# A change to a kernel

A Trainium2 kernel in Tile. Each change is traced through the code before it is run; then its result is given, and at the end why.

## The inputs

From the reference program:

~~~python
D_MODEL = 1024
BATCH = 1
SEQ = 512
DEPTH = 2
N_MIXERS = 4
D_FF = 2816
EPS = 1e-6
S5_GROUP = 16
S5_GROUPS = D_MODEL // S5_GROUP
S5_STATE = 64
DT_MIN = 1e-3
DT_MAX = 1e-1
CONV_W = 31
GM_CHUNK = 128
GM_E = 2 * D_MODEL
GM_HEADS = 8
HEAD_DIM = 64
AT_HEADS = D_MODEL // HEAD_DIM
PATTERNS = ((128, 1), (512, 4), (2048, 16))
N_PATTERNS = len(PATTERNS)
BLOCK = 128
NUM_BUCKETS = 32
MAX_DISTANCE = 2048
kernel_name = "hybrid_interleaved_s5_conv_gmlp_dilated_attn"
~~~

The reference program's inputs, by name, type and shape:

~~~text
x: float32 [1, 512, 1024]
norm_pre: float32 [2, 3, 1024]
norm_post: float32 [2, 3, 1024]
ffn_w1: float32 [2, 2, 1024, 2816]
ffn_w3: float32 [2, 2, 1024, 2816]
ffn_w2: float32 [2, 2, 2816, 1024]
rel_bias: float32 [32, 48]
s5_w_in: float32 [1, 1024, 1024]
s5_a_re: float32 [1, 64, 64]
s5_a_im: float32 [1, 64, 64]
s5_log_dt: float32 [1, 64]
s5_b_re: float32 [1, 64, 64, 16]
s5_b_im: float32 [1, 64, 64, 16]
s5_c_re: float32 [1, 64, 16, 64]
s5_c_im: float32 [1, 64, 16, 64]
s5_d: float32 [1, 1024]
s5_w_glu: float32 [1, 1024, 1024]
s5_b_glu: float32 [1, 1024]
s5_w_out: float32 [1, 1024, 1024]
cv_w_in: float32 [1, 1024, 2048]
cv_b_in: float32 [1, 2048]
cv_dw: float32 [1, 31, 1024]
cv_dw_b: float32 [1, 1024]
cv_ln_g: float32 [1, 1024]
cv_ln_b: float32 [1, 1024]
cv_w_out: float32 [1, 1024, 1024]
cv_b_out: float32 [1, 1024]
gm_w_in: float32 [0, 1024, 4096]
gm_b_in: float32 [0, 4096]
gm_ln_g: float32 [0, 2048]
gm_ln_b: float32 [0, 2048]
gm_w_s: float32 [0, 8, 128, 128]
gm_b_s: float32 [0, 8, 128]
gm_w_out: float32 [0, 2048, 1024]
gm_b_out: float32 [0, 1024]
at_w_qkv: float32 [0, 1024, 9216]
at_w_out: float32 [0, 1024, 1024]
~~~

## The kernel

This version passes the check below. Parts that the changes do not touch are left out, as marked.

~~~python
from contextlib import ExitStack
import concourse.bass as bass
import concourse.tile as tile
from concourse import mybir
from concourse._compat import with_exitstack
F32 = mybir.dt.float32
F32R = mybir.dt.float32r
AF = mybir.ActivationFunctionType
ALU = mybir.AluOpType
P = 128
T = 512
NK = 8
NF = 22
EPS_SUM = 1024e-6
V_PRE, V_POST, V_BGLU, V_CBIN, V_DWB, V_LNG, V_LNB, V_CBOUT, V_DW = 0, 48, 96, 104, 120, 128, 136, 144, 152
CONV_W = 31
ND = 9
C_METHOD = "DGDGTTTX"
X_TAPS = 20
BUD_D = (5, 9, 9, 9, 18, 18)
BUD_G = (7, 7, 7, 7, 12, 12)
@with_exitstack
def trunk(ctx: ExitStack, tc: tile.TileContext, h, plan):
    nc = tc.nc
    PE, ACT, DVE, POOL = nc.tensor, nc.scalar, nc.vector, nc.gpsimd
    ctx.enter_context(tc.manual_schedule())
    cpool = ctx.enter_context(tc.tile_pool(name="cpool", bufs=1))
    pages = ctx.enter_context(tc.tile_pool(name="pages", bufs=39))
    rawp = ctx.enter_context(tc.tile_pool(name="rawp", bufs=3))
    statp = ctx.enter_context(tc.tile_pool(name="statp", bufs=2))
    tmpp = ctx.enter_context(tc.tile_pool(name="tmpp", bufs=5))
    psp = ctx.enter_context(tc.tile_pool(name="psp", bufs=8, space=bass.MemoryType.PSUM))
    count = [0]
    def nm(s):
        count[0] += 1
        return f"{s}{count[0]}"
    def page(dt=F32R):
        return pages.tile([P, 2, T], dt, tag="pg", name=nm("pg"))
    def flat(v):
        return v.rearrange("p a b -> p (a b)")
    def tmp():
        return tmpp.tile([P, T], F32, tag="tmp", name=nm("tmp"))
    def psum():
        return psp.tile([P, T], F32, tag="ps", name=nm("ps"))
    x = cpool.tile([P, NK, T], F32, name="x")
    vec = cpool.tile([P, h["vec"].shape[1]], F32, name="vec")
    gsc = cpool.tile([P, 96], F32, name="gsc")
    ones = cpool.tile([P, P], F32, name="ones")
    eps = cpool.tile([P, 1], F32, name="eps")
    lng = cpool.tile([P, 8], F32, name="lng")
    units = [h[name][i] for name, i in plan["units"]]
    NU = len(units)
    raws, halves = {}, {}
    ptr = {"dma": 0, "split": 0}
    lo_engine = [DVE]
    def w_dma(n):
        while ptr["dma"] <= min(n, NU - 1):
            r = rawp.tile([P, 1024], F32, tag="raw", name=nm("raw"))
            nc.sync.dma_start(out=r, in_=units[ptr["dma"]])
            raws[ptr["dma"]] = r
            ptr["dma"] += 1
    def want(n):
        while ptr["split"] <= min(n, NU - 1):
            u = ptr["split"]
            w_dma(u)
            r = raws.pop(u)
            hi, lo = page(), page()
            hv, lv = hi.rearrange("p a b -> p (a b)"), lo.rearrange("p a b -> p (a b)")
            ACT.copy(hv, r)
            lo_engine[0].tensor_tensor(lv, r, hv.bitcast(F32), op=ALU.subtract)
            halves[u] = tuple(v.rearrange("p (k m) -> p k m", m=P) for v in (hv, lv))
            ptr["split"] += 1
            w_dma(u + 3)
    def mm3(out, u, s, xh, xl, start, stop):
        hi, lo = halves[u]
        PE.matmul(out, lhsT=hi[:, s, :], rhs=xh, start=start, stop=False)
        PE.matmul(out, lhsT=hi[:, s, :], rhs=xl, start=False, stop=False)
        PE.matmul(out, lhsT=lo[:, s, :], rhs=xh, start=False, stop=stop)
    def stat(acc):
        ps = psum()
        PE.matmul(ps[:, : acc.shape[1]], lhsT=ones, rhs=acc, start=True, stop=True)
        return ps[:, : acc.shape[1]]
    def rsqrt_steps(ps, y):
        n = y.shape[1]
        y0, u = tmp()[:, :n], tmp()[:, :n]
        ACT.activation(y0, ps, AF.Abs_reciprocal_sqrt, bias=eps)
        return [
            lambda: DVE.scalar_tensor_tensor(u, y0, -0.5, y0, op0=ALU.mult, op1=ALU.mult),
            lambda: DVE.scalar_tensor_tensor(u, ps, EPS_SUM, u, op0=ALU.add, op1=ALU.mult),
            lambda: DVE.scalar_tensor_tensor(y, u, 1.5, y0, op0=ALU.add, op1=ALU.mult),
        ]
    def rsqrt(ps, y):
        for f in rsqrt_steps(ps, y):
            f()
    def stat_tile():
        return statp.tile([P, T], F32, tag="acc", name=nm("acc"))
    def y_tile():
        return statp.tile([P, T], F32, tag="y", name=nm("y"))
    bg = {q: [] for q in "DEKTQP"}
    def pump(q, n=1):
        while n and bg[q]:
            if next(bg[q][0], StopIteration) is StopIteration:
                bg[q].pop(0)
            else:
                n -= 1
    def flush():
        while any(bg.values()):
            for q in "DEQKTP":
                pump(q)
    FULL = slice(0, T)
    HALVES = (slice(0, T // 2), slice(T // 2, T))
    def split_hi(k, cs, xn, pre, acc2):
        ACT.activation(xn[k][:, 0, cs], x[:, k, cs], AF.Copy, scale=gsc[:, pre + k : pre + k + 1])
        if k == 0:
            ACT.activation(acc2[:, cs], x[:, k, cs], AF.Square)
        else:
            sq = tmp()
            ACT.activation(sq[:, cs], x[:, k, cs], AF.Square)
            POOL.tensor_tensor(acc2[:, cs], acc2[:, cs], sq[:, cs], op=ALU.add)
    def split_lo(k, cs, xn, pre):
        g = gsc[:, pre + k : pre + k + 1]
        DVE.scalar_tensor_tensor(
            xn[k][:, 1, cs], x[:, k, cs], g, xn[k][:, 0, cs].bitcast(F32), op0=ALU.mult, op1=ALU.subtract
        )
    def entry_step(k, cs, xn, u0, ps4, outs=range(4)):
        for j in outs:
            mm3(ps4[j][:, cs], u0 + j, k, xn[k][:, 0, cs], xn[k][:, 1, cs], k == 0, k == NK - 1)
    def start(pre):
        xn = [page() for _ in range(NK)]
        acc2 = stat_tile()
        ps4 = [psum() for _ in range(4)]
        want(1)
        for k in range(NK):
# ... lines 134 to 142 left out
    def entry_norm(e):
        ps = stat(e["acc2"])
        e["y"] = y_tile()
        rsqrt(ps, e["y"])
    def proj(u0, nk, rhs, post, nl, pre, xn, bias=None, lead=None):
        acc, acc2 = stat_tile(), stat_tile()
        hp = [page(F32) for _ in range(4)]
        hs = [hp[m // 2][:, m % 2, :] for m in range(NK)]
        un = u0 + nk
        def unit(m, k):
            return u0 + (m * nk + k) // 8, (m * nk + k) % 8
        def product(m, k, ps, cs):
            u, s = unit(m, k)
            mm3(ps, u, s, rhs[k][:, 0, cs], rhs[k][:, 1, cs], k == 0, k == nk - 1)
        def evac(m, ps, cs):
            b = 0.0 if bias is None else bias[:, m : m + 1]
            if m == 0:
                ACT.activation(acc[:, cs], ps, AF.Square, bias=b)
            else:
                sq = tmp()
                ACT.activation(sq[:, cs], ps, AF.Square, bias=b)
                DVE.tensor_tensor(acc[:, cs], acc[:, cs], sq[:, cs], op=ALU.add)
        def copy(m, ps, cs):
            if bias is None:
                DVE.tensor_copy(hs[m][:, cs], ps)
            else:
                DVE.tensor_scalar(hs[m][:, cs], ps, bias[:, m : m + 1], None, op0=ALU.add)
        if lead is not None:
            want(unit(3, nk - 1)[0])
            ps4 = [psum() for _ in range(4)]
            for s in range(2 * nk + 2):
                ck = lead(s)
                if ck:
                    for m in range(4):
                        product(m, ck[1], ps4[m][:, ck[0]], ck[0])
            want(unit(4, nk - 1)[0])
            for m in range(4):
                evac(m, ps4[m], FULL)
                copy(m, ps4[m], FULL)
        pend = None
        for m in range(0 if lead is None else 4, NK - nl):
            ps = psum()
            for k in range(nk):
                if k == 0 or unit(m, k)[1] == 0:
                    want(min(unit(m, k)[0] + 2, un - 1))
                product(m, k, ps, FULL)
                if k == 1 and pend:
                    evac(*pend)
                    copy(*pend)
# ... lines 192 to 197 left out
        want(un - 1)
        if pre is not None:
            want(un + 2)
        ACT.preload_act_table(AF.Abs_reciprocal_sqrt)
        last = range(NK - nl, NK)
        A, B = HALVES
        n = T // 2
        y = y_tile()
        for m in last:
            ps = psum()[:, :n]
            for k in range(nk):
                product(m, k, ps, A)
            evac(m, ps, A)
            copy(m, ps, A)
        psb = {}
        for i, (m, k) in enumerate((m, k) for m in last for k in range(nk)):
            if i == 8:
                sa = stat(acc[:, A])
                if pre is not None:
                    want(un + 3)
                rsqrt(sa, y[:, A])
            if k == 0:
                psb[m] = psum()[:, :n]
            product(m, k, psb[m], B)
            if k == nk - 1 and m != NK - 1:
                evac(m, psb[m], B)
                copy(m, psb[m], B)
        pb = psb[NK - 1]
        todo = [(cs, k) for cs in HALVES for k in range(NK)]
        ps4 = [psum() for _ in range(4)] if pre is not None else None
        ts = {}
        def scaled(cs, k):
            ts[cs.start, k] = t = tmp()
            DVE.tensor_tensor(t[:, cs], hs[k][:, cs], y[:, cs], op=ALU.mult)
        def added(cs, k):
            t = ts.pop((cs.start, k))
            DVE.scalar_tensor_tensor(
                x[:, k, cs], t[:, cs], gsc[:, post + k : post + k + 1], x[:, k, cs], op0=ALU.mult, op1=ALU.add
            )
            if pre is not None:
                split_hi(k, cs, xn, pre, acc2)
            else:
                (nc.sync, nc.scalar)[k % 2].dma_start(out=h["out"][:, k, cs], in_=x[:, k, cs])
        side = []
        for s in range(len(todo) + 2):
            if s < len(todo):
                scaled(*todo[s])
            if side:
                side.pop(0)()
            if 1 <= s <= len(todo):
                added(*todo[s - 1])
            if s >= 2 and pre is not None:
                cs, k = todo[s - 2]
                split_lo(k, cs, xn, pre)
# ... lines 252 to 255 left out
            if s == 4:
                sb = stat(acc[:, B])
                side = rsqrt_steps(sb, y[:, B])
        return {"xn": xn, "ps": ps4, "acc2": acc2, "u": un} if pre is not None else None
    def ffn(e, post, pre, new_xn=None):
        u0, xn = e["u"], e["xn"]
        g = []
        def evac(m, pa, pb):
            y = e["y"]
            a, b = tmp(), tmp()
            DVE.tensor_tensor(a, pa, y, op=ALU.mult)
            ACT.activation(a, a, AF.Silu)
            DVE.tensor_tensor(b, pb, y, op=ALU.mult)
            DVE.tensor_tensor(a, a, b, op=ALU.mult)
            t = page()
            ACT.copy(t[:, 0, :], a)
            DVE.tensor_tensor(t[:, 1, :], a, t[:, 0, :].bitcast(F32), op=ALU.subtract)
            g.append(t)
        pend = None
        for m in range(2, NF):
            pump("Q")
            pa, pb = psum(), psum()
            for j, ps in enumerate((pa, pb)):
                want(u0 + 2 * m + j)
                for k in range(NK):
                    mm3(ps, u0 + 2 * m + j, k, xn[k][:, 0, :], xn[k][:, 1, :], k == 0, k == NK - 1)
                    if m == 2 and j == 0 and k == 4:
                        entry_norm(e)
                    if j == 1 and k == 3:
                        pump("K")
            if m == 2:
# ... lines 287 to 296 left out
            pump("Q", 1 + m % 2)
            lo_engine[0] = POOL if bg["D"] and not bg["E"] else DVE
        evac(*pend)
        return proj(u0 + 2 * NF, NF, g, post, 1, pre, g[:NK])
    if any(k == "s5" for k, _ in plan["subs"]):
        drp = ctx.enter_context(tc.tile_pool(name="drp", bufs=1, space=bass.MemoryType.DRAM))
        tab_d = drp.tile([8, P, 3584], F32, name="tab_d")
        f_d = drp.tile([256, P], F32, name="f_d")
        u_d = drp.tile([8, P, T], F32, name="u_d")
        y_d = drp.tile([8, P, T], F32, name="y_d")
        m4 = cpool.tile([P, 32], F32, name="m4")
    def s5_params(tb, F):
        scr = [page(F32).rearrange("p a (b n) -> p (a b) n", n=32) for _ in range(2)]
        ident = tmp()[:, :P]
        prm = tmp()[:, :96]
        nc.sync.dma_start(out=prm, in_=h["s5p"])
        nc.sync.dma_start(out=ident, in_=h["ident"])
        ar, ai, ldt = (prm[:, 32 * i : 32 * i + 32] for i in range(3))
        free = [s[:, j, :] for s in scr for j in range(32)]
        def new():
            return free.pop()
        def tt(a, b, op, o=None):
            o = new() if o is None else o
            DVE.tensor_tensor(o, a, b, op=op)
            return o
        def ts(a, c, op, c2=None, op2=None, o=None):
            o = new() if o is None else o
            if op2 is None:
                DVE.tensor_scalar(o, a, c, None, op0=op)
            else:
                DVE.tensor_scalar(o, a, c, c2, op0=op, op1=op2)
            return o
        def stt(a, c, b, op, op2, o=None):
            o = new() if o is None else o
            DVE.scalar_tensor_tensor(o, a, c, b, op0=op, op1=op2)
            return o
        M, A, S = ALU.mult, ALU.add, ALU.subtract
        MAGIC = 12582912.0
        def rnd(v):
            ts(v, MAGIC, A, o=v)
            return ts(v, MAGIC, S, o=v)
        def give(*vs):
            free.extend(vs)
        def exp(v, o):
            c = ts(v, -104.0, ALU.max, 89.0, ALU.min)
# ... lines 342 to 392 left out
        def cmul(a, b, o):
            t1, t2 = tt(a[0], b[0], M), tt(a[1], b[1], M)
            t3, t4 = tt(a[0], b[1], M), tt(a[1], b[0], M)
            tt(t1, t2, S, o=o[0])
            tt(t3, t4, A, o=o[1])
            give(t1, t2, t3, t4)
            return o
# ... lines 400 to 403 left out
        tt(dt, ai, M, o=v)
        cs, sn = new(), new()
# ... lines 406 to 421 left out
        tt(mag, cs, M, o=a1[0])
        tt(mag, sn, M, o=a1[1])
# ... lines 424 to 428 left out
        tt(mag, mag, M, o=mag)
        tt(mag, mag, M, o=m4)
# ... lines 431 to 433 left out
        tt(den, t2, A, o=den)
        DVE.reciprocal(den, den)
        f = (new(), new())
        tt(nr, ar, M, o=f[0])
        tt(a1[1], ai, M, o=t2)
        tt(f[0], t2, A, o=f[0])
        tt(a1[1], ar, M, o=f[1])
        tt(nr, ai, M, o=t2)
        tt(f[1], t2, S, o=f[1])
        tt(f[0], den, M, o=f[0])
        tt(f[1], den, M, o=f[1])
# ... lines 445 to 452 left out
        yield
        ft = tmp()[:, :256].rearrange("p (a c) -> p a c", a=2)
        for a in range(2):
            ps = psum()
            PE.transpose(ps[:, :P], F[:, a * P : a * P + P], ident)
            DVE.tensor_copy(ft[:, a, :], ps[:, :P])
        nc.sync.dma_start(out=f_d.rearrange("(a r) c -> r a c", a=2), in_=ft)
        yield
    def s5_turn(tb):
        H = page(F32).rearrange("p r (q c) -> p r q c", c=16)
# ... lines 463 to 473 left out
        for i in range(8):
            E = page(F32).rearrange("p r (q c) -> p r q c", q=4)
# ... lines 476 to 488 left out
    def s5_in():
        M, A, S = ALU.mult, ALU.add, ALU.subtract
        def load(i):
            bt, fb = page(F32), page(F32)
            nc.sync.dma_start(out=flat(bt), in_=h["s5b"][i, :, :1024])
            for t in range(4):
                src = f_d[t * 64 + i * 8 : t * 64 + i * 8 + 8, :].rearrange("r c -> (r c)")
                nc.sync.dma_start(out=flat(fb)[32 * t : 32 * t + 32, :], in_=src.partition_broadcast(32))
            return bt, fb
# ... lines 498 to 510 left out
    def s5_ops(tb, F):
        M, A, S = ALU.mult, ALU.add, ALU.subtract
        Fv = F.rearrange("p (t i r q) -> p t i r q", t=4, i=8, r=2)
        quads = lambda z: z.rearrange("p (q k g) -> p q k g", q=4, k=4)
        def load(i):
            cb = page(F32)
            nc.sync.dma_start(out=flat(cb)[:, :640], in_=h["s5b"][i, :, 1024:])
            return flat(cb)[:, :640].rearrange("p (n q g) -> p n q g", n=5, q=4)
        def kernels(i, v, qm, bx, ps):
            for q in range(4):
                for r in range(2):
                    PE.matmul(
                        ps[:, q * P : q * P + P],
                        lhsT=bx[:, r, q * P : q * P + P],
                        rhs=qm[:, r, q].rearrange("p k g -> p (k g)"),
                        start=r == 0,
                        stop=r == 1,
                    )
            bg["T"].append(toeplitz(i, v, bx, ps))
            yield
        def toeplitz(i, v, bx, ps):
            mm = bx[:, 0, :]
            DVE.memset(mm, 0.0)
            mv, pv = quads(mm), quads(ps)
            for t in range(4):
                s = slice(32 * t, 32 * t + 32)
                DVE.tensor_copy(mv[s, :, t:4, :], pv[s, :, 0 : 4 - t, :])
                DVE.tensor_tensor(mv[s, :, t, :], mv[s, :, t, :], v[s, 4], op=A)
            nc.sync.dma_start(out=tab_d[i, :, 3072:3584], in_=mm)
            yield
        nxt = load(0)
        for i in range(8):
            v, nxt = nxt, load(i + 1) if i < 7 else None
            qm, wk = page(F32).rearrange("p r (q k g) -> p r q k g", q=4, k=4), flat(page(F32))
            w, w2 = wk[:, :T], tmp()
            q4 = wk[:, T : T + 256].rearrange("p (r q g) -> p r q g", r=2, q=4)
            bb = wk[:, T + 256 :].rearrange("p (r q g) -> p r q g", r=2, q=4)
            pows = {n: tb[n][:, 4 * i : 4 * i + 4, :] for n in ("ar", "ai", "nar", "nai")}
            for r, (n0, n1) in enumerate((("ar", "nai"), ("nai", "nar"))):
                for o, ks in ((qm[:, r], slice(0, 4)), (q4[:, r].unsqueeze(2), slice(4, 5))):
                    nk = ks.stop - ks.start
                    t = (w, w2)[r][:, : 128 * nk].rearrange("p (q k g) -> p q k g", q=4, k=nk)
                    c0, c1 = (v[:, j].unsqueeze(2).to_broadcast([P, 4, nk, 32]) for j in (0, 1))
                    w0, w1 = (pows[n][:, :, ks].unsqueeze(3).to_broadcast([P, 4, nk, 32]) for n in (n0, n1))
                    eng = (DVE, POOL)[r]
                    eng.tensor_tensor(o, c0, w0, op=M)
# ... lines 557 to 574 left out
            for r in range(2):
                ACT.copy(quads(bx[:, r]), bb[:, r].unsqueeze(2).to_broadcast([P, 4, 4, 32]))
            bg["K"].append(kernels(i, v, qm, bx, psum()))
            yield
    def s5_prep():
        def params():
            p0, p1 = (flat(page(F32)) for _ in range(2))
            F, tb = p0[:, 640:896], {}
            for j, n in enumerate(("ar", "ai", "nar", "nai")):
                tb[n] = p0[:, 160 * j : 160 * j + 160].rearrange("p (q k) -> p q k", k=5)
            for j, n in enumerate(("er", "ei")):
                tb[n] = p1[:, 224 * j : 224 * j + 224].rearrange("p (j q) -> p j q", j=7)
            tb["turn"] = lambda: bg["E"].append(s5_turn(tb))
            yield from s5_params(tb, F)
            bg["Q"].append(s5_ops(tb, F))
            bg["P"].append(s5_in())
        bg["D"].append(params())
    def s5(e, post, pre):
        u0, xn = e["u"], e["xn"]
        M, A, D = ALU.mult, ALU.add, ALU.subtract
        tabs, wk, st, yf, yhl = {}, {}, {}, {}, {}
        yfp = [None] * 4
        quad = lambda v: v.rearrange("p (q c) -> p q c", q=4)
        def load(i, parts):
            if i > 7:
                return
            for a in parts:
                v = page(F32)
                n = 512 if a == 3 else 1024
                nc.sync.dma_start(out=flat(v)[:, :n], in_=tab_d[i, :, 1024 * a : 1024 * a + n])
                tabs.setdefault(i, {})[a] = v.rearrange("p r (q s) -> p r q s", q=4)
        def stack(i):
            if i > 7:
                return
            u, mu = tmp(), tabs[i][3]
            DVE.tensor_tensor(u, banks.pop(i), e["y"], op=M)
            nc.sync.dma_start(out=u_d[i], in_=u)
            src = u_d[i].rearrange("(q f) (t c) -> t f q c", q=4, t=4)
            for t in range(4):
                nc.sync.dma_start(out=mu[32 * t : 32 * t + 32, 1], in_=src[t])
        def inputs(i):
            p, mu = tabs[i][0], tabs[i][3]
            wk[i] = [quad(psum()) for _ in range(2)]
            for r, b in enumerate(wk[i]):
                for j in range(4):
                    PE.matmul(b[:, j, :], lhsT=p[:, r, j, :], rhs=mu[:, 1, j, :], start=True, stop=True)
        def turn(i):
            b0, b1 = wk[i]
            c, s = tabs[i][2][:, 0], tabs[i][2][:, 1]
            X, Y = (page(F32).rearrange("p r (q c) -> p r q c", q=4) for _ in range(2))
# ... lines 625 to 629 left out
            POOL.tensor_tensor(X[:, 1], X[:, 1], Y[:, 1], op=D)
            cf = tmp()
            POOL.memset(quad(cf)[:, :, 0:1], 0.0)
            ACT.copy(quad(cf)[:, :, 1:], m4[:, 4 * i : 4 * i + 4].unsqueeze(2).to_broadcast([P, 4, P - 1]))
            wk[i] = X, Y, cf
        def scan(i):
# ... lines 636 to 642 left out
            S = page(F32).rearrange("p r (q c) -> p r q c", q=4)
# ... lines 644 to 647 left out
        def back(i):
            X, Y, cf = wk.pop(i)
            S = st[i]
            n = P - 1
            c, s = (tabs[i][2][:, r, :, :n] for r in range(2))
            DVE.tensor_tensor(S[:, 1, :, 1:], Y[:, 0, :, :n], s, op=M)
            POOL.tensor_tensor(S[:, 1, :, 1:], S[:, 1, :, 1:], Y[:, 1, :, :n], op=A)
            DVE.tensor_tensor(X[:, 0, :, :n], Y[:, 0, :, :n], c, op=M)
            DVE.tensor_tensor(S[:, 0, :, 1:], X[:, 0, :, :n], X[:, 1, :, :n], op=D)
        def outputs(i):
            p, q, E, mu = (tabs[i][a] for a in range(4))
            del tabs[i]
            S = st.pop(i)
            ps = psum()
            for j in range(4):
                o = ps[:, j * P : j * P + P]
                PE.matmul(o, lhsT=mu[:, 0, j, :], rhs=mu[:, 1, j, :], start=True, stop=False)
                PE.matmul(o, lhsT=q[:, 0, j, :], rhs=S[:, 0, j, :], start=False, stop=False)
                PE.matmul(o, lhsT=q[:, 1, j, :], rhs=S[:, 1, j, :], start=False, stop=True)
            ys = tmp()
            ACT.activation(ys, ps, AF.Gelu_apprx_tanh)
            dst = y_d[i].rearrange("(q f) (t c) -> t f q c", q=4, t=4)
# ... lines 670 to 675 left out
        def parts(i):
            if i < 0:
                return
            t = page()
            ACT.copy(t[:, 0, :], yf[i])
            DVE.tensor_tensor(t[:, 1, :], yf[i], t[:, 0, :].bitcast(F32), op=D)
            yhl[i] = t
        banks = {j: e["ps"][j] for j in range(4)}
        def win(j, norm=False):
            want(u0 + j + 1)
            banks[j] = psum()
            for k in range(NK):
                mm3(banks[j], u0 + j, k, xn[k][:, 0, :], xn[k][:, 1, :], k == 0, k == NK - 1)
                if norm and k == 4:
                    entry_norm(e)
        g0 = u0 + 8
        g4 = []
        def glu_step(k):
            if k < 0:
                return
            if k == 0:
                g4.extend(psum() for _ in range(4))
            for j in range(4):
                mm3(g4[j], g0 + j, k, yhl[k][:, 0, :], yhl[k][:, 1, :], k == 0, k == NK - 1)
# ... lines 700 to 722 left out
            load(i, (1,))
            load(i + 3, (3,))
            stack(i + 3)
            back(i - 1)
            scan(i)
            if i == 2:
                want(g0 + 3)
            glu_step(i - 3)
            outputs(i - 1)
        parts(5)
        back(7)
        glu_step(5)
        outputs(7)
        parts(6)
        glu_step(6)
        parts(7)
        glu_step(7)
        ACT.preload_act_table(AF.Sigmoid)
        z = []
        def gate(j, ps):
            sg = tmp()
            ACT.activation(sg, ps, AF.Sigmoid, bias=vec[:, V_BGLU + j : V_BGLU + j + 1])
            DVE.tensor_tensor(sg, sg, yf[j], op=M)
            t = page()
            ACT.copy(t[:, 0, :], sg)
            DVE.tensor_tensor(t[:, 1, :], sg, t[:, 0, :].bitcast(F32), op=D)
            z.append(t)
        want(g0 + 4)
        for j in range(4):
            gate(j, g4[j])
        for j in range(4, 8):
            want(g0 + j + 1)
            ps = psum()
            for k in range(NK):
                mm3(ps, g0 + j, k, yhl[k][:, 0, :], yhl[k][:, 1, :], k == 0, k == NK - 1)
            gate(j, ps)
        return proj(u0 + 16, NK, z, post, 2, pre, [page() for _ in range(NK)])
    if any(k == "conv" for k, _ in plan["subs"]):
        drc = ctx.enter_context(tc.tile_pool(name="drc", bufs=1, space=bass.MemoryType.DRAM))
        z_d = drc.tile([8, P, T], F32, name="z_d")
        c_d = drc.tile([8, P, T], F32, name="c_d")
    def conv(e, post, pre):
        u0, xn = e["u"], e["xn"]
        M, A, S = ALU.mult, ALU.add, ALU.subtract
        nat = lambda v: v.rearrange("p (c t) -> p t c", t=4)
        per = lambda v: v.rearrange("p (t c) -> p t c", t=4)
        quad = lambda v: v.rearrange("p (q c) -> p q c", q=4)
        cp = [page(F32) for _ in range(4)]
        cs = [cp[i // 2][:, i % 2, :] for i in range(NK)]
        sums, kp = page(F32), page(F32)
        s1, s2, nk = sums[:, 0, :], sums[:, 1, :], kp[:, 0, :]
        zs, ops = {}, {}
        queue = {"D": [], "G": []}
        fin = []
        def dw(i, w):
            return vec[:, V_DW + 31 * i + w : V_DW + 31 * i + w + 1]
        def gate(i, pa, pb):
            y = e["y"]
            a, b = tmp(), tmp()
            DVE.tensor_tensor(b, pb, y, op=M)
            ACT.activation(b, b, AF.Sigmoid, bias=vec[:, V_CBIN + 8 + i : V_CBIN + 9 + i])
            DVE.tensor_tensor(a, pa, y, op=M)
            bi = vec[:, V_CBIN + i : V_CBIN + i + 1]
            if C_METHOD[i] == "T":
                DVE.scalar_tensor_tensor(a, a, bi, b, op0=A, op1=M)
                nc.sync.dma_start(out=z_d[i], in_=a)
                z = pages.tile([P, 4, P + 8], F32, tag="pg", name=nm("pg"))
                POOL.memset(z[:, :, 0:8], 0.0)
                src = z_d[i].rearrange("(q f) (t c) -> t f q c", q=4, t=4)
                for t in range(4):
                    nc.sync.dma_start(out=z[32 * t : 32 * t + 32, :, 8:], in_=src[t])
                zs[i] = z
                return
            z = flat(page(F32))
            POOL.memset(z[:, 0:32], 0.0)
            DVE.scalar_tensor_tensor(nat(z[:, 32:544]), per(a), bi, per(b), op0=A, op1=M)
            n = {"D": CONV_W, "G": 0, "X": X_TAPS}[C_METHOD[i]]
            fp = flat(page(F32)) if n else None
            f = [fp[:, :T], fp[:, T:]] if n else None
            if n:
                queue["D"].append(taps_dve(i, z, n, f))
            if n < CONV_W:
                queue["G"].append(taps_pool(i, z, n, f))
        def total(i, a, b, eng):
            eng.tensor_tensor(per(cs[i]), nat(a), nat(b), op=A)
            fin.append(lambda: shifted(i))
        def taps_dve(i, z, n, acc):
            last = n < CONV_W
            for w in range(n):
                v = z[:, 2 + w : 2 + w + T]
                a = acc[w % 2]
                if w == 0 and last:
                    DVE.scalar_tensor_tensor(nat(a), nat(v), dw(i, w), per(nk), op0=M, op1=A)
                elif w == 0:
                    DVE.tensor_scalar(a, v, dw(i, w), None, op0=M)
                elif w == 1:
                    DVE.tensor_scalar(a, v, dw(i, w), vec[:, V_DWB + i : V_DWB + i + 1], op0=M, op1=A)
                else:
                    DVE.scalar_tensor_tensor(a, v, dw(i, w), a, op0=M, op1=A)
                yield
            if last:
                DVE.tensor_tensor(acc[0], acc[0], acc[1], op=A)
            else:
                total(i, acc[0], acc[1], DVE)
            yield
        def taps_pool(i, z, n, part):
            gp, hp = flat(page(F32)), flat(page(F32))
            acc, free = gp[:, :T], [gp[:, T:], hp[:, :T], hp[:, T:]]
            for w in range(n, CONV_W):
                v = z[:, 2 + w : 2 + w + T]
                if w == n:
                    b = vec[:, V_DWB + i : V_DWB + i + 1] if n == 0 else 0.0
                    ACT.activation(acc, v, AF.Identity, scale=dw(i, w), bias=b)
                else:
                    a = free[w % 3]
                    ACT.activation(a, v, AF.Copy, scale=dw(i, w))
                    if w < CONV_W - 1 or n:
                        POOL.tensor_tensor(acc, acc, a, op=A)
                    else:
                        total(i, acc, a, POOL)
                yield
            if n:
                fin.append(lambda: total(i, acc, part[0], DVE))
        def shifted(i):
            if i == 0:
                ps = psum()
                PE.matmul(ps, lhsT=ones, rhs=cs[0], start=True, stop=True)
                ACT.activation(nk, ps, AF.Copy, scale=-1.0 / P)
                fin.append(lambda: sums_of(0))
            else:
                sums_of(i)
        seen = []
        def sums_of(i):
            if C_METHOD[i] == "T":
                DVE.scalar_tensor_tensor(cs[i], cs[i], vec[:, V_DWB + i : V_DWB + i + 1], nk, op0=A, op1=A)
            elif C_METHOD[i] != "X":
                DVE.tensor_tensor(cs[i], cs[i], nk, op=A)
            if not seen:
                ACT.activation(s2, cs[i], AF.Square)
            else:
                sq = tmp()
                ACT.activation(sq, cs[i], AF.Square)
                DVE.tensor_tensor(s1, cs[seen[0]] if len(seen) == 1 else s1, cs[i], op=A)
                DVE.tensor_tensor(s2, s2, sq, op=A)
            seen.append(i)
        def operators(i):
            t = C_METHOD[:i].count("T")
            op = []
            for a in range(5):
                v = flat(page(F32))
                n = min(1024, 4 * ND * P - 1024 * a)
                nc.sync.dma_start(out=v[:, :n], in_=h["toep"][t, :, 1024 * a : 1024 * a + n])
                op += [v[:, P * d : P * d + P] for d in range(n // P)]
            ops[i] = op
        def banded(i):
            z, op = zs.pop(i), ops.pop(i)
            ps = psum()
            for q in range(4):
                for d in range(ND):
                    PE.matmul(
                        ps[:, q * P : q * P + P],
                        lhsT=op[ND * q + d],
                        rhs=z[:, q, 8 - d : 8 - d + P],
                        start=d == 0,
                        stop=d == ND - 1,
                    )
            c = tmp()
            ACT.copy(c, ps)
            dst = c_d[i].rearrange("(q f) (t c) -> t f q c", q=4, t=4)
            for t in range(4):
                nc.sync.dma_start(out=dst[t], in_=quad(c[32 * t : 32 * t + 32, :]))
            nc.sync.dma_start(out=cs[i], in_=c_d[i])
            fin.append(lambda: shifted(i))
        def step(kind, n):
            while n and queue[kind]:
                if next(queue[kind][0], StopIteration) is StopIteration:
                    queue[kind].pop(0)
                else:
                    n -= 1
        def finish():
            now, fin[:] = list(fin), []
            for f in now:
                f()
        tt = [i for i in range(NK) if C_METHOD[i] == "T"]
        pend = None
        want(u0 + 7)
        for i in range(2, NK):
            want(u0 + 2 * i + 1)
            pa, pb = psum(), psum()
            for j, ps in enumerate((pa, pb)):
                for k in range(NK):
                    mm3(ps, u0 + 2 * i + j, k, xn[k][:, 0, :], xn[k][:, 1, :], k == 0, k == NK - 1)
                    if i == 2 and j == 0 and k == 4:
                        entry_norm(e)
            want(u0 + 2 * i + 3)
            if i == 2:
                ACT.preload_act_table(AF.Sigmoid)
                for n in range(2):
                    gate(n, e["ps"][2 * n], e["ps"][2 * n + 1])
            else:
                gate(*pend)
            pend = i, pa, pb
            if i in tt:
                operators(i)
            finish()
            step("D", BUD_D[i - 2])
            step("G", BUD_G[i - 2])
            if i - 2 in tt:
                banded(i - 2)
        gate(*pend)
        want(u0 + 16 + 3)
        for i in (6, 7):
            if i in tt:
                banded(i)
        while queue["D"] or queue["G"]:
            step("D", 2)
            step("G", 1)
        while fin:
            finish()
        ACT.preload_act_table(AF.Abs_reciprocal_sqrt)
        p1, p2 = stat(s1), stat(s2)
        q, v, y0, w = tmp(), tmp(), tmp(), tmp()
        yp = page(F32)
        y, my = yp[:, 0, :], yp[:, 1, :]
        for cs_ in HALVES:
            ACT.activation(q[:, cs_], p1[:, cs_], AF.Square, scale=1.0 / 32)
            DVE.tensor_tensor(v[:, cs_], p2[:, cs_], q[:, cs_], op=S)
            ACT.activation(y0[:, cs_], v[:, cs_], AF.Abs_reciprocal_sqrt, bias=eps)
        ACT.preload_act_table(AF.Silu)
        def newton(c):
            return [
                lambda: DVE.scalar_tensor_tensor(w[:, c], y0[:, c], -0.5, y0[:, c], op0=M, op1=M),
                lambda: DVE.scalar_tensor_tensor(w[:, c], v[:, c], EPS_SUM, w[:, c], op0=A, op1=M),
                lambda: DVE.scalar_tensor_tensor(y[:, c], w[:, c], 1.5, y0[:, c], op0=A, op1=M),
                lambda: DVE.scalar_tensor_tensor(my[:, c], p1[:, c], 1.0 / 1024, y[:, c], op0=M, op1=M),
            ]
        for f in newton(HALVES[0]):
            f()
        side = newton(HALVES[1])
        rhs = [page() for _ in range(NK)]
        todo = [(c, k) for c in HALVES for k in range(NK)]
        def lead(s):
            if s < len(todo):
                c, k = todo[s]
                DVE.tensor_tensor(cs[k][:, c], cs[k][:, c], y[:, c], op=M)
                if side:
                    side.pop(0)()
                DVE.tensor_tensor(cs[k][:, c], cs[k][:, c], my[:, c], op=S)
                ACT.activation(
                    cs[k][:, c], cs[k][:, c], AF.Silu, scale=lng[:, k : k + 1], bias=vec[:, V_LNB + k : V_LNB + k + 1]
                )
                ACT.copy(rhs[k][:, 0, c], cs[k][:, c])
            if s >= 2:
                c, k = todo[s - 2]
                DVE.tensor_tensor(rhs[k][:, 1, c], cs[k][:, c], rhs[k][:, 0, c].bitcast(F32), op=S)
                return c, k
        return proj(
            u0 + 16, NK, rhs, post, 2, pre, [page() for _ in range(NK)], bias=vec[:, V_CBOUT : V_CBOUT + 8], lead=lead
        )
    nc.scalar.dma_start(out=vec, in_=h["vec"])
    for k in range(NK):
        nc.sync.dma_start(out=x[:, k, :], in_=h["x"][:, k, :])
        if k == 0:
            w_dma(1)
    w_dma(2)
    DVE.memset(ones, 1.0)
    DVE.memset(eps, EPS_SUM)
    for i, (lay, sub) in enumerate([(a, b) for a in range(2) for b in range(3)]):
        DVE.tensor_scalar(gsc[:, i * 8 : i * 8 + 8], vec[:, V_PRE + i * 8 : V_PRE + i * 8 + 8], 32.0, None, op0=ALU.mult)
        f = 32.0 if sub == 1 else 16.0
# ... lines 993 to 1002 left out
    for i, (kind, idx) in enumerate(subs):
        pre = subs[i + 1][1] * 8 if i + 1 < len(subs) else None
        post = 48 + idx * 8
        if kind == "ffn":
            e = ffn(e, post, pre)
        elif kind == "s5":
            e = s5(e, post, pre)
        else:
            e = conv(e, post, pre)
def lay_out(inputs, subs):
# ... lines 1013 to 1015 left out
    def cols(v):
        return v.reshape(-1, P).T
    def square(w):
        return np.ascontiguousarray(w.reshape(-1, P, w.shape[1] // P, P).transpose(2, 1, 0, 3)).reshape(-1, P, 1024)
    for kind, idx in subs:
        i, s = divmod(idx, 3)
        if kind == "ffn":
            j = s // 2
            w13 = np.stack([square(a["ffn_w1"][i, j]), square(a["ffn_w3"][i, j])], 1).reshape(44, P, 1024)
            w2 = a["ffn_w2"][i, j].reshape(NF, P, NK, P).transpose(2, 0, 1, 3).reshape(22, 8, P, P)
            h[f"w13_{idx}"] = w13
            h[f"w2_{idx}"] = np.ascontiguousarray(w2.transpose(0, 2, 1, 3)).reshape(22, P, 1024)
            units += [(f"w13_{idx}", n) for n in range(44)] + [(f"w2_{idx}", n) for n in range(22)]
        elif kind == "s5":
            for n in ("w_in", "w_glu", "w_out"):
                h["s5_" + n] = square(a["s5_" + n][0])
                units += [("s5_" + n, m) for m in range(8)]
            two = lambda v: v[0].reshape(32, 2, 64).transpose(1, 2, 0).reshape(P, 32)
            dt = np.broadcast_to(a["s5_log_dt"][:, :, None], (1, 64, 64))
            h["s5p"] = np.concatenate([two(a["s5_a_re"]), two(a["s5_a_im"]), two(dt)], 1)
            nat = np.zeros((5, 2, 64, 32, 2, 16), np.float32)
            bt = np.zeros((2, 4, 2, 16, 32, 2, 64), np.float32)
            dd = a["s5_d"][0].reshape(32, 2, 16)
            d = np.zeros((4, 2, 16, 32, 2, 16), np.float32)
            for r, n in enumerate(("re", "im")):
                b = a["s5_b_" + n][0].reshape(32, 2, 64, 16)
                c = a["s5_c_" + n][0].reshape(32, 2, 16, 64)
                for g in range(2):
                    nat[r, g, :, :, g, :] = c[:, g].transpose(2, 0, 1)
                    nat[2 + r, g, :, :, g, :] = b[:, g].transpose(1, 0, 2)
                    bt[r, :, g, :, :, g, :] = b[:, g].transpose(2, 0, 1)[None]
            for g in range(2):
                for k in range(16):
                    d[:, g, k, :, g, k] = dd[:, g, k][None]
            nat = nat.reshape(5, P, 8, 128)
            nat[4] = d.reshape(P, 8, 128)
            bt = bt.reshape(2, P, 8, 512)
            h["s5b"] = np.concatenate(
                [bt.transpose(2, 1, 0, 3).reshape(8, P, 1024), nat.transpose(2, 1, 0, 3).reshape(8, P, 640)], 2
            )
            h["ident"] = np.eye(P, dtype=np.float32)
        else:
            w = square(a["cv_w_in"][0]).reshape(2, 8, P, 1024)
            h["cv_w_in"] = np.ascontiguousarray(w.transpose(1, 0, 2, 3)).reshape(16, P, 1024)
            h["cv_w_out"] = square(a["cv_w_out"][0])
            units += [("cv_w_in", m) for m in range(16)] + [("cv_w_out", m) for m in range(8)]
            toep = np.zeros((NK, 4, 32, 4, ND, 4, 32), np.float32)
            taps = a["cv_dw"][0].reshape(CONV_W, NK, 4, 32)
            f = np.arange(32)
            for dl in range(ND):
                for t in range(4):
                    for t2 in range(4):
                        w = 30 - (4 * dl + t2 - t)
                        if 0 <= w < CONV_W:
                            toep[:, t, f, :, dl, t2, f] = taps[w].transpose(2, 0, 1)
            toep = toep.reshape(NK, P, 4 * ND * P)
            h["toep"] = toep[[i for i in range(NK) if C_METHOD[i] == "T"]]
    parts = [cols(a["norm_pre"].reshape(-1)), cols(a["norm_post"].reshape(-1))]
    parts += [cols(a[n][0]) for n in ("s5_b_glu", "cv_b_in", "cv_dw_b", "cv_ln_g", "cv_ln_b", "cv_b_out")]
    parts.append(a["cv_dw"][0].reshape(CONV_W, NK, P).transpose(2, 1, 0).reshape(P, NK * CONV_W))
    h["vec"] = np.ascontiguousarray(np.concatenate(parts, 1))
    xt = a["x"][0].reshape(T // 4, 4, NK, P).transpose(3, 2, 1, 0)
    h["x"] = np.ascontiguousarray(xt).reshape(P, NK, T)
    return h, {"units": units, "subs": subs}
SUBS = [("ffn", 0), ("s5", 1), ("ffn", 2), ("ffn", 3), ("conv", 4), ("ffn", 5)]
def kernel(**inputs):
    import numpy as np
    import concourse.bacc as bacc
    from concourse.bass_utils import run_bass_kernel_spmd
    arrays, plan = lay_out(inputs, SUBS)
    nc = bacc.Bacc("TRN2", target_bir_lowering=False, num_devices=1)
    h = {n: nc.dram_tensor(n, v.shape, mybir.dt.from_np(v.dtype), kind="ExternalInput").ap() for n, v in arrays.items()}
    h["out"] = nc.dram_tensor("out", (P, NK, T), F32, kind="ExternalOutput").ap()
    with tile.TileContext(nc) as tc:
        trunk(tc, h, plan)
    r = run_bass_kernel_spmd(nc, [arrays], core_ids=[0])
    o = r.results[0]["out"].reshape(P, NK, 4, T // 4).transpose(3, 2, 1, 0)
    return np.ascontiguousarray(o).reshape(1, T, 1024)
~~~

## The check

Each version is built for the chip and then run in the instruction-level simulator with its race detector on. The run must end, and the outputs must be finite and agree with the reference within bounds. A version can fail by a data race, a semaphore race, a deadlock, NaN or inf, wrong values, a read of memory that it has not written, or a refusal by the build. The simulator fills memory that was never written with NaN and refuses most reads of bytes that still belong to an earlier tile. Tile gives a tile its slot at its first write; tiles of one tag take their slots in the order in which the code first writes them, while other ready work may be reordered; a deadlock over slots is found when the kernel is built.

## Change 1, to the kernel above

~~~diff
--- before.py
+++ after.py
@@ -15,10 +15,9 @@
 V_PRE, V_POST, V_BGLU, V_CBIN, V_DWB, V_LNG, V_LNB, V_CBOUT, V_DW = 0, 48, 96, 104, 120, 128, 136, 144, 152
 CONV_W = 31
 ND = 9
-C_METHOD = "DGDGTTTX"
-X_TAPS = 20
-BUD_D = (5, 9, 9, 9, 18, 18)
-BUD_G = (7, 7, 7, 7, 12, 12)
+C_TAPS = (31, 0, 16, None, None, None, None, 20)
+BUD_D = (6, 9, 9, 16, 16, 16)
+BUD_G = (7, 7, 7, 13, 13, 13)
 @with_exitstack
 def trunk(ctx: ExitStack, tc: tile.TileContext, h, plan):
     nc = tc.nc
@@ -769,8 +768,7 @@
         quad = lambda v: v.rearrange("p (q c) -> p q c", q=4)
         cp = [page(F32) for _ in range(4)]
         cs = [cp[i // 2][:, i % 2, :] for i in range(NK)]
-        sums, kp = page(F32), page(F32)
-        s1, s2, nk = sums[:, 0, :], sums[:, 1, :], kp[:, 0, :]
+        nk = stat_tile()
         zs, ops = {}, {}
         queue = {"D": [], "G": []}
         fin = []
@@ -783,7 +781,7 @@
             ACT.activation(b, b, AF.Sigmoid, bias=vec[:, V_CBIN + 8 + i : V_CBIN + 9 + i])
             DVE.tensor_tensor(a, pa, y, op=M)
             bi = vec[:, V_CBIN + i : V_CBIN + i + 1]
-            if C_METHOD[i] == "T":
+            if C_TAPS[i] is None:
                 DVE.scalar_tensor_tensor(a, a, bi, b, op0=A, op1=M)
                 nc.sync.dma_start(out=z_d[i], in_=a)
                 z = pages.tile([P, 4, P + 8], F32, tag="pg", name=nm("pg"))
@@ -796,7 +794,7 @@
             z = flat(page(F32))
             POOL.memset(z[:, 0:32], 0.0)
             DVE.scalar_tensor_tensor(nat(z[:, 32:544]), per(a), bi, per(b), op0=A, op1=M)
-            n = {"D": CONV_W, "G": 0, "X": X_TAPS}[C_METHOD[i]]
+            n = C_TAPS[i]
             fp = flat(page(F32)) if n else None
             f = [fp[:, :T], fp[:, T:]] if n else None
             if n:
@@ -807,11 +805,10 @@
             eng.tensor_tensor(per(cs[i]), nat(a), nat(b), op=A)
             fin.append(lambda: shifted(i))
         def taps_dve(i, z, n, acc):
-            last = n < CONV_W
             for w in range(n):
                 v = z[:, 2 + w : 2 + w + T]
                 a = acc[w % 2]
-                if w == 0 and last:
+                if w == 0 and i == NK - 1:
                     DVE.scalar_tensor_tensor(nat(a), nat(v), dw(i, w), per(nk), op0=M, op1=A)
                 elif w == 0:
                     DVE.tensor_scalar(a, v, dw(i, w), None, op0=M)
@@ -820,7 +817,7 @@
                 else:
                     DVE.scalar_tensor_tensor(a, v, dw(i, w), a, op0=M, op1=A)
                 yield
-            if last:
+            if n < CONV_W:
                 DVE.tensor_tensor(acc[0], acc[0], acc[1], op=A)
             else:
                 total(i, acc[0], acc[1], DVE)
@@ -853,20 +850,24 @@
                 sums_of(i)
         seen = []
         def sums_of(i):
-            if C_METHOD[i] == "T":
+            if C_TAPS[i] is None:
                 DVE.scalar_tensor_tensor(cs[i], cs[i], vec[:, V_DWB + i : V_DWB + i + 1], nk, op0=A, op1=A)
-            elif C_METHOD[i] != "X":
+            elif i < NK - 1:
                 DVE.tensor_tensor(cs[i], cs[i], nk, op=A)
-            if not seen:
-                ACT.activation(s2, cs[i], AF.Square)
-            else:
-                sq = tmp()
-                ACT.activation(sq, cs[i], AF.Square)
-                DVE.tensor_tensor(s1, cs[seen[0]] if len(seen) == 1 else s1, cs[i], op=A)
-                DVE.tensor_tensor(s2, s2, sq, op=A)
-            seen.append(i)
+            sq = tmp()
+            ACT.activation(sq, cs[i], AF.Square)
+            seen.append((cs[i], sq))
+        def add_sums():
+            if not ps12:
+                ps12.extend((psum(), psum()))
+            while seen:
+                first, last = not added, len(added) == NK - 1
+                for ps, v in zip(ps12, seen.pop(0)):
+                    PE.matmul(ps, lhsT=ones, rhs=v, start=first, stop=last)
+                added.append(0)
+        ps12, added = [], []
         def operators(i):
-            t = C_METHOD[:i].count("T")
+            t = C_TAPS[:i].count(None)
             op = []
             for a in range(5):
                 v = flat(page(F32))
@@ -903,9 +904,10 @@
             now, fin[:] = list(fin), []
             for f in now:
                 f()
-        tt = [i for i in range(NK) if C_METHOD[i] == "T"]
+        banks = [i for i in range(NK) if C_TAPS[i] is None]
         pend = None
         want(u0 + 7)
+        operators(banks[0])
         for i in range(2, NK):
             want(u0 + 2 * i + 1)
             pa, pb = psum(), psum()
@@ -922,25 +924,26 @@
             else:
                 gate(*pend)
             pend = i, pa, pb
-            if i in tt:
-                operators(i)
             finish()
             step("D", BUD_D[i - 2])
             step("G", BUD_G[i - 2])
-            if i - 2 in tt:
-                banded(i - 2)
+            if i - 1 in banks:
+                banded(i - 1)
+                if i < NK - 1:
+                    operators(i)
         gate(*pend)
         want(u0 + 16 + 3)
-        for i in (6, 7):
-            if i in tt:
-                banded(i)
         while queue["D"] or queue["G"]:
             step("D", 2)
             step("G", 1)
+            if len(added) < 5:
+                finish()
+                add_sums()
         while fin:
             finish()
+            add_sums()
         ACT.preload_act_table(AF.Abs_reciprocal_sqrt)
-        p1, p2 = stat(s1), stat(s2)
+        p1, p2 = ps12
         q, v, y0, w = tmp(), tmp(), tmp(), tmp()
         yp = page(F32)
         y, my = yp[:, 0, :], yp[:, 1, :]
@@ -1069,7 +1072,7 @@
                         if 0 <= w < CONV_W:
                             toep[:, t, f, :, dl, t2, f] = taps[w].transpose(2, 0, 1)
             toep = toep.reshape(NK, P, 4 * ND * P)
-            h["toep"] = toep[[i for i in range(NK) if C_METHOD[i] == "T"]]
+            h["toep"] = toep[[i for i in range(NK) if C_TAPS[i] is None]]
     parts = [cols(a["norm_pre"].reshape(-1)), cols(a["norm_post"].reshape(-1))]
     parts += [cols(a[n][0]) for n in ("s5_b_glu", "cv_b_in", "cv_dw_b", "cv_ln_g", "cv_ln_b", "cv_b_out")]
     parts.append(a["cv_dw"][0].reshape(CONV_W, NK, P).transpose(2, 1, 0).reshape(P, NK * CONV_W))
~~~

### Trace

1. The diff, hunk by hunk.
 - `C_TAPS` replaces `C_METHOD` and `X_TAPS`: tile 0 has 31 DVE taps, tile 1 none, tile 2 has 16, tiles 3 to 6 go to the PE and tile 7 has 20. `BUD_D` and `BUD_G` change.
 - `nk = stat_tile()` replaces page storage (tag "acc", two slots). `s1` and `s2` go.
 - `gate` tests `C_TAPS[i] is None` and takes `n = C_TAPS[i]`.
 - `taps_dve`: the `nk` seed applies only at `i == NK - 1`; the final add applies at `n < CONV_W`.
 - `sums_of`: squares go to `tmp()` tiles kept in `seen`. The new `add_sums` runs ones-matmuls into two "ps" tiles, `ps12`.
 - `operators` counts `None`. `banks` is [3, 4, 5, 6], with `operators(3)` before the loop, then `banded(i-1)` and `operators(i)` inside it.
 - The tail loops call `finish` and `add_sums`; `p1, p2 = ps12`. `h["toep"]` now has four tiles.

2. Do the operator tables match? `toep[[3,4,5,6]]` gives indices 0 to 3, and `C_TAPS[:i].count(None)` gives 0, 1, 2, 3 for i = 3 to 6. Five pieces of up to 1024 columns cover 4·9·128 = 4608. Closed.

3. Does every `banded` find its operands? At i=4, `gate(*pend)` runs with pend = 3, so `zs[3]` exists; `operators(3)` ran before the loop. `banded(3)` runs, then `operators(4)`. At i=5 `gate(4)` precedes `banded(4)`. At i=7 `banded(6)` follows `gate(6)`, with `operators(6)` issued at i=6; `i < NK - 1` stops an `operators(7)`. Closed.

4. Tap bias for tile 2: `taps_dve` adds `V_DWB` at w=1 and `taps_pool` takes 0.0 because n is 16, so the bias enters once. Its `sums_of` adds `nk` once. Tile 7 receives `nk` through `per(nk)` at w=0 and is skipped by `elif i < NK - 1`. The arithmetic is consistent.

5. When does tile 0 finish? `taps_dve(0)` needs 31 `next` calls for taps and a 32nd that runs `total`. With `BUD_D` = (6, 9, 9, 16, 16, 16): i=2 reaches 6, i=3 reaches 15, i=4 reaches 24. At i=5 the eighth of 16 calls is the 32nd and runs `total(0, ...)`, which appends `shifted(0)` to `fin`. The remaining 8 go to tile 2. The earlier `BUD_D` reached 32 at i=5 too.

6. When is `nk` first written? Only `ACT.activation(nk, ps, AF.Copy, scale=-1.0 / P)` writes it, in the `i == 0` branch of `shifted`. Within an iteration the order is gate, `finish()`, `step("D", ...)`, `step("G", ...)`, `banded`. Since `shifted(0)` is appended during the i=5 step, after that iteration's `finish()`, it runs in `finish()` of i=6.

7. Who reads `nk` first? `banded(3)` at i=4 ends with `fin.append(lambda: shifted(i))`, here `shifted(3)`. `finish()` at i=5 calls it; 3 is not 0, so `sums_of(3)` runs. `C_TAPS[3] is None` holds, so it issues `DVE.scalar_tensor_tensor(cs[3], cs[3], vec[...], nk, op0=A, op1=M...)`; the quoted operators should be `op0=A, op1=A`, with `nk` as the second tensor either way. That is one whole iteration before the write in step 6.

8. Could something bring `shifted(0)` forward? At the start of i=5 `fin` holds only `shifted(3)`: tile 0 stands at 24 of 32, and tile 1 on the G queue stands at 7+7+7 = 21 of 31. Nothing else touches `nk`, and `stat_tile()` itself writes nothing. A dependency tracker cannot order a read after a write that the code issues later; that write is at most made to wait for the read. So the first access to `nk` is a read. In the old code the first PE tile was 4, `banded(4)` ran at i=6 and `shifted(4)` at i=7, after `shifted(0)` at i=6; the removed timing was what kept the order. This one follows to a failure.

9. What does that read return? `nk` has no slot before its first write; if the "acc" address is bound for the read, the bytes are either never written in its name or belong to an earlier accumulator. Either way they are not `-mean`. The simulator refuses most reads of another tile's bytes, and fresh memory is NaN.

10. Slots of tag "tmp" (five). The squares wait in `seen` until after the loop: `sums_of(3)` at i=5, tiles 1 and 4 at i=6, tiles 0 and 5 at i=7. That is five held tiles when `banded(6)` at i=7 asks for `c = tmp()`. Is this a deadlock? The first post-loop `add_sums` reads `(cs[3], sq)` on PE; its operands are written already and its PSUM tiles come from eight, of which few are live (pa, pb and the banded bank). PE can proceed past `banded(6)` without the ACT copy, so the release can come. Tight, but the printed lines do not show a closed cycle.

11. Accumulation flags in `add_sums`: `first` and `last` go by `len(added)`, 0 and 7, with eight tiles in all. The two groups are in separate "ps" tiles of one 2 KiB bank each (512 fp32), so neither start clears the other's written-bits; the Trainium skill's PSUM page gives one bank as the clear's reach along the free dimension. Closed.

12. `p1` and `p2` are read by ACT and DVE only, at most one PSUM tensor per DVE instruction: `v = p2 - q` has `q` in SBUF. Legal.

13. Weighing: step 7 is certain on every schedule, because the issue order of the Python fixes it, and it comes before the tail work of steps 10 and 11. The slot pressure of step 10 is only possible. The forecast is a read of `nk` before anything has written it.

Verdict before the run: it reads memory that it has not written, or goes out of bounds (chance of passing: 4 in 100).

### Result

The version read memory that it had not written, or went out of bounds.

~~~text
RuntimeError: Attempt to read data for sbuf tensor acc1549_10668 (id: 1325) accessed memory that's potentially conflicting with
  - acc1406_9533 (line 95, id: 1197)
~~~

## Trying a fix

Step 7 found it: `acc1549_10668` (id 1325) is `nk`, read unwritten where `acc1406_9533` (id 1197), an earlier "acc" tile, still owns the bytes. One cure is to run `total(0)` by `i == 4`, before `banded(3)`; with five "tmp" slots, that earlier release also calls for draining squares inside the loop.

~~~diff
--- before.py
+++ after.py
@@ -17,5 +17,5 @@
 ND = 9
 C_TAPS = (31, 0, 16, None, None, None, None, 20)
-BUD_D = (6, 9, 9, 16, 16, 16)
+BUD_D = (6, 9, 17, 16, 16, 16)
 BUD_G = (7, 7, 7, 13, 13, 13)
 @with_exitstack
@@ -926,4 +926,6 @@
             pend = i, pa, pb
             finish()
+            if seen:
+                add_sums()
             step("D", BUD_D[i - 2])
             step("G", BUD_G[i - 2])
~~~

6 + 9 + 17 = 32 calls queue `shifted(0)` ahead of `shifted(3)`, so `nk` is written first. Without the drain, four squares would be held when `gate(6)` needs two of five "tmp" slots, while `banded(6)` holds PE: a deadlock. Draining leaves no square past its iteration. The two `ps12` banks now live earlier; with two `pa, pb` pairs, the mean and the banded product, at most eight are needed. Pages remain the lesser risk. Chance of passing: 85 in 100.

The patched version passed the check.

The pass fits 6 + 9 + 17 = 32 calls by `i == 4`, so `nk` is written before tile 3 reads it. The patch cures the order. No run had the new `BUD_D` without `if seen:` and `add_sums()`, so the forecast deadlock is unproven; the patched version was not run on a chip. The drain gives up summing only after the loop: PE now meets those products between projections. The eight calls could also go earlier in `BUD_D`.

## Why change 1 failed

The rule is from the code: a read issued before the only write of a value cannot get that value, and no later write can be ordered in front of it. In the passing kernel the first PE tile was 4, so `shifted(4)` came at i=7, after `shifted(0)` at i=6. A chip would be harmed (not run): `cs[3]` would take stale bytes in place of minus tile 0's mean.

The trace in hindsight. Steps 6 and 7 decided it and hold: write at i=6, first read at i=5. Steps 5 and 8 recount alike: 24 of 32 D calls before i=5, the 32nd being the eighth of 16, and 21 of 31 G calls. Step 7 corrects its own misquoted operators on the spot.

The message settles step 9's alternative: bytes of an earlier "acc" tile, not NaN.

Step 10 found no closed cycle, and the result agrees: a deadlock over slots is found when the kernel is built, and the message is the simulator's refusal of a read, which comes after the build. Its count of five held squares fits the failing order; the patched version drains `seen` inside the loop, so it never holds those five together. No step rested on left-out lines.

To carry over. When a change alters the budgets or which tiles reach a deferred queue first, list for each value that one tile computes and the others read the iteration of its write and of its earliest read, counting generator calls against the budgets. Where both fall in one iteration, as at i=5 in the patched version, compare their places in the queue.
